# Expert routing phase: head scores kept in two slots that the selection works in place, with the score evacuation and the expert products reordered on TensorE and ScalarE

A Trainium2 kernel in raw Bass, reviewed for correctness before it was run.

## The reference

~~~python
import math
import jax, jax.numpy as jnp
from jax import lax
import numpy as np
D_MODEL = 1024
BATCH = 1
SEQ = 512
DEPTH = 1
HEAD_DIM = 64
ATTN_HEADS = 8
ATTN_KV_HEADS = 2
ATTN_WIDTH = ATTN_HEADS * HEAD_DIM
KV_WIDTH = ATTN_KV_HEADS * HEAD_DIM
WINDOW = 128
BLOCK = 128
RWKV_HEADS = 8
RWKV_WIDTH = RWKV_HEADS * HEAD_DIM
MIX_WIDTH = ATTN_WIDTH + RWKV_WIDTH
DECAY_LORA = 64
ICLR_LORA = 64
GATE_LORA = 128
ATTN_COLS = ATTN_WIDTH + 2 * KV_WIDTH
RWKV_COLS = 3 * RWKV_WIDTH + DECAY_LORA + ICLR_LORA + GATE_LORA
IN_COLS = ATTN_COLS + RWKV_COLS
PEER_HEADS = 8
PEER_NKEYS = 128
PEER_EXPERTS = PEER_NKEYS * PEER_NKEYS
PEER_QDIM = 256
PEER_HALF = PEER_QDIM // 2
PEER_TOPK = 16
PEER_CHUNK = 128
LN_EPS = 1e-5
GN_EPS = 64e-5
kernel_name = 'hymba_swa_sink_rwkv7_peer_deepnorm_adaln'
def _layer_norm(x, g, b):
    xf = x.astype(jnp.float32)
    mu = jnp.mean(xf, axis=-1, keepdims=True)
    var = jnp.mean(jnp.square(xf - mu), axis=-1, keepdims=True)
    return ((xf - mu) * lax.rsqrt(var + LN_EPS)).astype(x.dtype) * g + b
def _sliding_window_sink_attention(q, k, v, sink):
    B, S, H, Dh = q.shape
    KV = k.shape[2]
    G = H // KV
    NB = S // BLOCK
    qb = q.reshape(B, NB, BLOCK, KV, G, Dh)
    kb = k.reshape(B, NB, BLOCK, KV, Dh)
    vb = v.reshape(B, NB, BLOCK, KV, Dh)
    prev = lambda t: jnp.concatenate([jnp.zeros_like(t[:, :1]), t[:, :-1]], axis=1)
    kw = jnp.concatenate([prev(kb), kb], axis=2)
    vw = jnp.concatenate([prev(vb), vb], axis=2)
    s = jnp.einsum('bnqkgd,bnjkd->bnkgqj', qb, kw).astype(jnp.float32) * (Dh ** -0.5)
    qpos = jnp.arange(BLOCK)[:, None] + BLOCK
    kpos = jnp.arange(2 * BLOCK)[None, :]
    dist = qpos - kpos
    allowed = (dist >= 0) & (dist < WINDOW)
    valid = (jnp.arange(NB)[:, None] * BLOCK - BLOCK + kpos) >= 0
    mask = allowed[None, :, :] & valid[:, None, :]
    s = jnp.where(mask[None, :, None, None, :, :], s, -jnp.inf)
    sink_l = sink.astype(jnp.float32).reshape(KV, G)[None, None, :, :, None, None]
    m = jnp.maximum(jnp.max(s, axis=-1, keepdims=True), sink_l)
    p = jnp.exp(s - m)
    p = p / (jnp.sum(p, axis=-1, keepdims=True) + jnp.exp(sink_l - m))
    o = jnp.einsum('bnkgqj,bnjkd->bnqkgd', p.astype(v.dtype), vw)
    return o.reshape(B, S, H * Dh)
def _rwkv7_time_mix(p, mu, w0, w2, a0, a2, g2, k_k, k_a, r_k, lnx_g, lnx_b):
    B, S, _ = p.shape
    p_prev = jnp.pad(p, ((0, 0), (1, 0), (0, 0)))[:, :-1]
    p = p + (p_prev - p) * mu
    o0 = RWKV_WIDTH
    r = p[..., 0:o0]
    k = p[..., o0:2 * o0]
    v = p[..., 2 * o0:3 * o0]
    wd = p[..., 3 * o0:3 * o0 + DECAY_LORA]
    ad = p[..., 3 * o0 + DECAY_LORA:3 * o0 + DECAY_LORA + ICLR_LORA]
    gd = p[..., 3 * o0 + DECAY_LORA + ICLR_LORA:]
    w_log = -jax.nn.softplus(-(w0 + jnp.tanh(wd) @ w2)) - 0.5
    decay = jnp.exp(-jnp.exp(w_log.astype(jnp.float32)))
    a = jax.nn.sigmoid(a0 + ad @ a2)
    g = jax.nn.sigmoid(gd) @ g2
    hs = lambda t: t.reshape(B, S, RWKV_HEADS, HEAD_DIM)
    r, k, v, a, decay = hs(r), hs(k), hs(v), hs(a), hs(decay)
    kk = hs(k.reshape(B, S, RWKV_WIDTH) * k_k).astype(jnp.float32)
    kk = kk * lax.rsqrt(jnp.maximum(jnp.sum(kk * kk, axis=-1, keepdims=True), 1e-24))
    k = k * (1.0 + (a - 1.0) * hs(jnp.broadcast_to(k_a, (B, S, RWKV_WIDTH))))
    f32 = jnp.float32
    tm = lambda t: jnp.moveaxis(t.astype(f32), 1, 0)
    xs = (tm(r), tm(decay), tm(k), tm(v), tm(-kk), tm(kk * a.astype(f32)))
    def step(state, inp):
        r_t, w_t, k_t, v_t, na_t, b_t = inp
        sa = jnp.einsum('bhvk,bhk->bhv', state, na_t)
        state = state * w_t[:, :, None, :] + sa[..., None] * b_t[:, :, None, :] + v_t[..., None] * k_t[:, :, None, :]
        return state, jnp.einsum('bhvk,bhk->bhv', state, r_t)
    state0 = jnp.zeros((B, RWKV_HEADS, HEAD_DIM, HEAD_DIM), f32)
    _, ys = lax.scan(step, state0, xs)
    y = jnp.moveaxis(ys, 0, 1)
    mean = jnp.mean(y, axis=-1, keepdims=True)
    var = jnp.mean(jnp.square(y - mean), axis=-1, keepdims=True)
    y = ((y - mean) * lax.rsqrt(var + GN_EPS)).reshape(B, S, RWKV_WIDTH).astype(p.dtype) * lnx_g + lnx_b
    bonus = jnp.sum(r * k * r_k, axis=-1, keepdims=True) * v
    return (y + bonus.reshape(B, S, RWKV_WIDTH)) * g
def _peer(h, wq, subkeys, U, V):
    B, S, D = h.shape
    T = B * S
    hf = h.reshape(T, D)
    q = (hf @ wq).reshape(T, PEER_HEADS, 2, PEER_HALF)
    s = jnp.einsum('thcd,hcnd->thcn', q, subkeys).astype(jnp.float32)
    sv, si = lax.top_k(s, PEER_TOPK)
    cand = sv[:, :, 0, :, None] + sv[:, :, 1, None, :]
    cidx = si[:, :, 0, :, None] * PEER_NKEYS + si[:, :, 1, None, :]
    fv, fpos = lax.top_k(cand.reshape(T, PEER_HEADS, PEER_TOPK * PEER_TOPK), PEER_TOPK)
    fidx = jnp.take_along_axis(cidx.reshape(T, PEER_HEADS, PEER_TOPK * PEER_TOPK), fpos, axis=-1)
    gates = jax.nn.softmax(fv, axis=-1).astype(h.dtype)
    def chunk(args):
        xc, ic, gc = args
        u = jnp.take(U, ic, axis=0)
        act = jax.nn.gelu(jnp.einsum('chkd,cd->chk', u, xc), approximate=False)
        vv = jnp.take(V, ic, axis=0)
        return jnp.einsum('chk,chkd->cd', gc * act, vv)
    nc = T // PEER_CHUNK
    y = lax.map(chunk, (hf.reshape(nc, PEER_CHUNK, D),
                        fidx.reshape(nc, PEER_CHUNK, PEER_HEADS, PEER_TOPK),
                        gates.reshape(nc, PEER_CHUNK, PEER_HEADS, PEER_TOPK)))
    return y.reshape(B, S, D)
def setup_inputs(seed: int = 0) -> dict:
    key = jax.random.key(seed)
    ks = jax.random.split(key, 32)
    L, D = DEPTH, D_MODEL
    beta = (8.0 * DEPTH) ** -0.25
    nrm = lambda i, shape, sc: jax.random.normal(ks[i], shape, jnp.float32) * sc
    uni = lambda i, shape, lo, hi: jax.random.uniform(ks[i], shape, jnp.float32, lo, hi)
    return {
        'x': nrm(0, (BATCH, SEQ, D), 1.0),
        'c': nrm(1, (BATCH, D), 1.0),
        'ada_w': nrm(2, (L, D, 6 * D), 0.5 * D ** -0.5),
        'ada_b': nrm(3, (L, 6 * D), 0.02),
        'w_in': nrm(4, (L, D, IN_COLS), D ** -0.5),
        'attn_sink': nrm(5, (L, ATTN_HEADS), 1.0),
        'shift_mu': uni(6, (L, RWKV_COLS), 0.0, 1.0),
        'decay_w0': uni(7, (L, RWKV_WIDTH), -6.0, 1.0),
        'decay_w2': nrm(8, (L, DECAY_LORA, RWKV_WIDTH), 0.5 * DECAY_LORA ** -0.5),
        'iclr_a0': nrm(9, (L, RWKV_WIDTH), 0.5),
        'iclr_a2': nrm(10, (L, ICLR_LORA, RWKV_WIDTH), 0.5 * ICLR_LORA ** -0.5),
        'gate_g2': nrm(11, (L, GATE_LORA, RWKV_WIDTH), GATE_LORA ** -0.5),
        'k_k': 0.85 + nrm(12, (L, RWKV_WIDTH), 0.05),
        'k_a': 1.0 + nrm(13, (L, RWKV_WIDTH), 0.05),
        'r_k': nrm(14, (L, RWKV_HEADS, HEAD_DIM), 0.1),
        'lnx_g': 1.0 + nrm(15, (L, RWKV_WIDTH), 0.05),
        'lnx_b': nrm(16, (L, RWKV_WIDTH), 0.02),
        'w_out': nrm(17, (L, MIX_WIDTH, D), beta * MIX_WIDTH ** -0.5),
        'ln1_g': 1.0 + nrm(18, (L, D), 0.05),
        'ln1_b': nrm(19, (L, D), 0.02),
        'peer_wq': nrm(20, (L, D, PEER_HEADS * PEER_QDIM), D ** -0.5),
        'peer_subkeys': nrm(21, (L, PEER_HEADS, 2, PEER_NKEYS, PEER_HALF), PEER_HALF ** -0.5),
        'peer_u': nrm(22, (L, PEER_EXPERTS, D), D ** -0.5),
        'peer_v': nrm(23, (L, PEER_EXPERTS, D), beta),
        'ln2_g': 1.0 + nrm(24, (L, D), 0.05),
        'ln2_b': nrm(25, (L, D), 0.02),
    }
def reference(x, c, ada_w, ada_b, w_in, attn_sink, shift_mu, decay_w0, decay_w2, iclr_a0, iclr_a2,
              gate_g2, k_k, k_a, r_k, lnx_g, lnx_b, w_out, ln1_g, ln1_b, peer_wq, peer_subkeys,
              peer_u, peer_v, ln2_g, ln2_b):
    B, S, D = x.shape
    alpha = (2.0 * DEPTH) ** 0.25
    cs = jax.nn.silu(c)
    for l in range(DEPTH):
        mod = cs @ ada_w[l] + ada_b[l]
        sh1, sc1, gt1, sh2, sc2, gt2 = [m[:, None, :] for m in jnp.split(mod, 6, axis=-1)]
        h = x * (1.0 + sc1) + sh1
        proj = h @ w_in[l]
        q = proj[..., :ATTN_WIDTH].reshape(B, S, ATTN_HEADS, HEAD_DIM)
        k = proj[..., ATTN_WIDTH:ATTN_WIDTH + KV_WIDTH].reshape(B, S, ATTN_KV_HEADS, HEAD_DIM)
        v = proj[..., ATTN_WIDTH + KV_WIDTH:ATTN_COLS].reshape(B, S, ATTN_KV_HEADS, HEAD_DIM)
        y_attn = _sliding_window_sink_attention(q, k, v, attn_sink[l])
        y_rwkv = _rwkv7_time_mix(proj[..., ATTN_COLS:], shift_mu[l], decay_w0[l], decay_w2[l], iclr_a0[l],
                                 iclr_a2[l], gate_g2[l], k_k[l], k_a[l], r_k[l], lnx_g[l], lnx_b[l])
        y = jnp.concatenate([y_attn, y_rwkv], axis=-1) @ w_out[l]
        x = _layer_norm(alpha * x + gt1 * y, ln1_g[l], ln1_b[l])
        h = x * (1.0 + sc2) + sh2
        y = _peer(h, peer_wq[l], peer_subkeys[l], peer_u[l], peer_v[l])
        x = _layer_norm(alpha * x + gt2 * y, ln2_g[l], ln2_b[l])
    return x
_drawn_inputs = setup_inputs
def setup_inputs(seed=0):
    import zlib
    import numpy as np
    out = dict(_drawn_inputs(seed))
    spreads = {}
    factors = {'ada_b': 3.45,
     'attn_sink': 21.866,
     'decay_w2': 8.0,
     'iclr_a0': 3.979,
     'iclr_a2': 3.739,
     'k_k': 31.046,
     'k_a': 7.782,
     'r_k': 2.736,
     'lnx_g': 8.0,
     'lnx_b': 41.765,
     'ln2_b': 2.812}
    for name, (base, spread) in spreads.items():
        noise = np.random.default_rng([zlib.crc32(name.encode()), seed]).standard_normal(out[name].shape)
        drawn = base * np.exp(spread * noise) if base else spread * noise
        out[name] = __import__('jax').numpy.asarray(drawn.astype(out[name].dtype))
    for name, factor in factors.items():
        out[name] = (out[name] * factor).astype(out[name].dtype)
    return out
~~~

## The kernel before

This version passed the check below.

Parts that the change does not touch are left out, as marked.

~~~python
import concourse.bass as bass
from concourse import mybir
from contextlib import ExitStack
import math
D = 1024
T = 512
P = 128
KD = D // P
NT = T // P
HD = 64
HEADS = 8
PAIRS = HEADS // 2
ATTN_COLS = 768
RW_TILES = 14
CH = 64
NKEYS = 128
TOPK = 16
AHEAD = 6
START = 8
LN_EPS = 1e-5
GN_EPS = 64e-5
ALPHA = 2.0 ** 0.25
KAPPA = math.exp(-0.5)
NEG = -1.0e30
# ... lines 25 to 27 left out
ALU = mybir.AluOpType
ACT = mybir.ActivationFunctionType
AX = mybir.AxisListType
R_C, R_ADAB, R_MU, R_W0, R_A0, R_KK, R_KA, R_RK, R_LXG, R_LXB = 0, 8, 56, 70, 74, 78, 82, 86, 90, 94
N_ROWS = 98
class Tally:
# ... lines 34 to 38 left out
    def inc(self, ins):
        ins.then_inc(self.sem, 1)
        self.local += 1
        return ins
    def enter(self, i, per):
        self.base, self.local, self.loop = self.base + self.local, 0, (i, per)
    def leave(self, turns):
        assert self.local == self.loop[1], (self.local, self.loop[1])
        self.base, self.local, self.loop = self.base + turns * self.local, 0, None
# ... lines 48 to 52 left out
def hybrid_layer(nc, x, c, ada_w, ada_b, w_in, attn_sink, shift_mu, decay_w0, decay_w2, iclr_a0, iclr_a2,
# ... lines 54 to 56 left out
    with ctx:
        held, phase = [], [1]
        starters = (nc.sync, nc.scalar, nc.vector, nc.gpsimd, nc.tensor)
        def sem(name):
            held.append(nc.alloc_semaphore(f"{name}_{phase[0]}"))
# ... lines 62 to 68 left out
        def keep(name, shape, dt=F32):
            return ctx.enter_context(nc.sbuf_tensor(name, shape, dt))
        bank = ctx.enter_context(nc.psum_tensor("bank", [P, 8 * 512], F32))
# ... lines 72 to 78 left out
        x1_kept = nc.dram_tensor("x1_kept", [NT, P, D], F32, kind="Internal").ap()
        gates = nc.dram_tensor("gates", [P, T // TB, NKEYS, TB], F32, kind="Internal").ap()
        mix = ExitStack()
        mix.__enter__()
        def mk(name, shape, dt=F32):
            return mix.enter_context(nc.sbuf_tensor(name, shape, dt))
# ... lines 85 to 88 left out
        PM = mk("PM", [P, RW_TILES, T])
        yT = wide
        SW = yT[:, 0:4, :]
        CS = yT[:, 4:8, :]
        AI = mk("AI", [P, PAIRS, T])
        GG = mk("GG", [P, PAIRS, T])
        KN = mk("KN", [P, PAIRS, T])
        BO = mk("BO", [P, PAIRS, T])
        PL = mk("PL", [P, PAIRS, T // CH])
# ... lines 98 to 108 left out
        wq = [asked.enter_context(nc.sbuf_tensor(f"wq{c}", [P, KD, P], F32)) for c in range(2)]
        sk = [asked.enter_context(nc.sbuf_tensor(f"sk{c}", [P, P], F32)) for c in range(2)]
# ... lines 111 to 117 left out
def emit_projections(nc, banks, sem, v):
# ... lines 119 to 125 left out
    with ctx:
        def sb(name, shape, dt=F32):
            return ctx.enter_context(nc.sbuf_tensor(name, shape, dt))
# ... lines 129 to 139 left out
        PD = sb("PD", [P, PAIRS, T])
# ... lines 141 to 169 left out
        def _(sp):
            for name, src, n in (("c", c, 8), ("ada_b", ada_b, 48), ("mu", shift_mu, 14), ("w0", decay_w0, 4),
# ... lines 172 to 175 left out
                flat = src.rearrange("o h d -> (o h d)") if name == "rk" else src.rearrange("o n -> (o n)")
                sp.dma_start(rows[at:at + n, :], flat.rearrange("(n p) -> n p", p=P)).then_inc(rows_in, 16)
            for t in range(NT):
                if t >= 2:
# ... lines 180 to 192 left out
            for dst, m in ((gt1, 2), (gt2, 5)):
                sp.dma_start(dst[:, :], flat[m * D:(m + 1) * D].partition_broadcast(P)).then_inc(gb_in, 16)
            def weights(i, n):
                sp.wait_ge(proj_up, START + 2 * i + (n + 1))
# ... lines 197 to 267 left out
        def _(act):
# ... lines 269 to 286 left out
            for p in range(PAIRS):
                for j, (dst, row) in enumerate(((SW, R_W0), (AI, R_A0), (GG, None))):
# ... lines 289 to 291 left out
                    if row is None:
                        act.activation(dst[:, p, :], src, ACT.Copy).then_inc(z_used, 1)
                    else:
                        act.activation(dst[:, p, :], src, ACT.Sigmoid, bias=par[:, row + p:row + p + 1])\
# ... lines 296 to 427 left out
        def _(dve):
# ... lines 429 to 502 left out
            for p in range(PAIRS):
                dve.wait_ge(ss_up, START + p + 1)
                dve.tensor_scalar(PD[:, p, :], banks[4 + p % 2][:, :], 1e-24, None, ALU.max).then_inc(ss_max, 1)
            for p in range(PAIRS):
                dve.wait_ge(ss_root, START + p + 1)
# ... lines 508 to 536 left out
def emit_mixing(nc, banks, sem, v):
# ... lines 538 to 541 left out
    with ctx:
        def sb(name, shape, dt=F32):
            return ctx.enter_context(nc.sbuf_tensor(name, shape, dt))
        LV = 6
# ... lines 546 to 550 left out
        AR = sb("AR", [P, 2, 4, P])
        Bs, Ks, Vs = (sb(n, [P, 4, P]) for n in ("Bs", "Ks", "Vs"))
        BHs, KHs = (sb(n, [P, 4, P]) for n in ("BHs", "KHs"))
        RH = sb("RH", [P, 2, HEADS, HD])
        VT = sb("VT", [P, HEADS * HD])
        BH, KH = (sb(n, [P, 2, 4, P]) for n in ("BH", "KH"))
        BM, KM = (sb(n, [P, HEADS, 2, P]) for n in ("BM", "KM"))
        PT = sb("PT", [P, HEADS, 2, P])
        NL = [[PT[:, 4 * g + 2 * b:4 * g + 2 * b + 2, :, :].rearrange("p a b c -> p (a b) c") for b in range(2)]
              for g in range(2)]
        DD, DT, XX = ([sb(f"{n}{g}", [P, 4, P]) for g in range(2)] for n in ("DD", "DT", "XX"))
        WW = sb("WW", [P, 2, HEADS, HD])
        QT = sb("QT", [P, 4, P])
        GT, HS = (sb(n, [P, 2, 4, P]) for n in ("GT", "HS"))
        dPL = sb("dPL", [P, 2, 4, P])
        S = [sb(f"S{c}", [P, 4, P]) for c in range(2)]
# ... lines 567 to 569 left out
        SC = KM[:, :, :, :].rearrange("p h u k -> p h (u k)")
        mx, nm, es, rs = (sb(n, [P, HEADS]) for n in ("mx", "nm", "es", "rs"))
        ON = sb("ON", [P, HEADS * HD])
# ... lines 573 to 580 left out
        def waits(eng, n):
            def now(name, k=1, per=1):
                eng.wait_ge(ev[name], START + n * per + k)
            def before(name, per=1):
                eng.wait_ge(ev[name], START + n * per)
            return now, before
        def cols(n):
# ... lines 588 to 596 left out
        def _(pool):
# ... lines 598 to 620 left out
            for s in S:
                step(pool.memset(s[:, :, :], 0.0))
            pool.tensor_scalar(mean2[:, :], diag2[:, :], 1.0 / HD, None, ALU.mult).then_inc(ev["ready"], 1)
            with pool.Fori(0, NT) as n:
                now, before = waits(pool, n)
# ... lines 626 to 711 left out
        def _(pe):
            pe.wait_ge(ev["ready"], START + 1)
            with pe.Fori(0, NT) as n:
# ... lines 715 to 807 left out
                for c in range(2):
# ... lines 809 to 819 left out
                    for p in range(4):
                        last = pe.matmul(banks[c][:, p * P:(p + 1) * P], GT[:, c, p, :], S[c][:, p, :],
                                         start=True, stop=True)
                    last.then_inc(ev["st"], 1)
                now("qks", 2, 2)
                now("hc", 2, 2)
# ... lines 826 to 860 left out
        def _(dve):
# ... lines 862 to 865 left out
            with dve.Fori(0, NT) as n:
# ... lines 867 to 871 left out
                dve.tensor_copy(Ks[:, :, :], PM[:, 4:8, cols(n)]).then_inc(ev["bks"], 1)
                def mask(bank, dst, name, g, e):
                    dve.tensor_tensor(dst[:, 4 * g + e:4 * g + e + 3:2, :, :].rearrange("p h u t -> p h (u t)"),
                                      banks[bank][:, :].rearrange("p (h u) -> p h u", h=2),
                                      masks[:, :, :].rearrange("p u t -> p (u t)").unsqueeze(1)
                                      .broadcast_to([P, 2, 2 * P]), ALU.mult).then_inc(ev[name], 1)
                before("y")
                for g in range(2):
# ... lines 880 to 923 left out
                now("va")
                dve.tensor_scalar(Yv[:, :, :], four(banks[5][:, :]), GN_EPS, None, ALU.add).then_inc(ev["vac"], 1)
                for g in range(2):
                    for e in range(2):
# ... lines 928 to 953 left out
                dve.tensor_tensor(ON[:, :].rearrange("p (h d) -> p h d", h=HEADS),
                                  banks[6][:, :].rearrange("p (h d) -> p h d", h=HEADS),
                                  rs[:, :].unsqueeze(2).broadcast_to([P, HEADS, HD]), ALU.mult)\
                    .then_inc(ev["oc"], 1)
                chain.leave(NT)
TB = 32
class Norm:
# ... lines 961 to 965 left out
    def moments(self, dve, step, t, tile):
# ... lines 967 to 969 left out
        step(dve.bn_aggr(out=self.mv[t % 2][:, :], in_=self.stats[t % 2][:, :, :].rearrange("p a b -> p (a b)")))
        return dve.tensor_scalar(self.sd[t % 2][:, :], self.mv[t % 2][:, 1:2], LN_EPS, None, ALU.add)
    def root(self, act, t):
        return act.activation(self.sd[t % 2][:, :], self.sd[t % 2][:, :], ACT.Sqrt)
# ... lines 974 to 980 left out
def expert_rows(experts):
    return experts[0].rearrange("(i j) d -> i j d", j=NKEYS)
def emit_mix_out(nc, banks, sem, v):
    (x, w_out, ln1_g, ln1_b, ident, mod, gt1, yT, x1_kept, h2, hh, hl, peer_wq, peer_subkeys, peer_u, wq, sk,
# ... lines 985 to 987 left out
    with ctx:
        def sb(name, shape, dt=F32):
            return ctx.enter_context(nc.sbuf_tensor(name, shape, dt))
# ... lines 991 to 1004 left out
        def _(sp):
# ... lines 1006 to 1008 left out
            sp.dma_start(xs[:, :, :], x[0].rearrange("(t p) d -> p t d", p=P)).then_inc(xs_in, 16)
            for dst, src in ((lg, ln1_g), (lb, ln1_b)):
                sp.dma_start(dst[:, :], src.rearrange("o n -> (o n)").partition_broadcast(P)).then_inc(ln_in, 16)
            for c in range(2):
                sp.dma_start(wq[c][:, :, :], query_weights(peer_wq)[:, :, c * P:(c + 1) * P]).then_inc(asked_in, 16)
# ... lines 1014 to 1023 left out
        def _(pe):
            def turn(t):
                pe.wait_ge(x1_up, START + t + 1)
                for h in range(2):
# ... lines 1028 to 1031 left out
            for t in range(NT):
# ... lines 1033 to 1041 left out
                if t >= 1:
                    if t >= 3:
                        pe.wait_ge(h_up, START + 8 * (t - 2))
                    turn(t - 1)
            pe.wait_ge(h_up, START + 8 * (NT - 2))
            turn(NT - 1)
        def split(dve, t):
            cols = slice(t * P, (t + 1) * P)
# ... lines 1050 to 1096 left out
class ExpertScores:
    def __init__(self, nc, sb, sem, prefix, banks, ident, hh, hl, ring, peer_u, urows):
# ... lines 1099 to 1103 left out
        self.u_in = [sem(f"{prefix}u_in{s}") for s in range(4)]
        self.turned, self.uh_up, self.uraw_up, self.ul_up, self.a_up, self.gelu_up = (
            sem(prefix + n) for n in ("turned", "uh_up", "uraw_up", "ul_up", "a_up", "gelu_up"))
        self.src = expert_rows(peer_u)
    def load(self, sp, i, s, tile):
        sp.dma_start(self.u[s][:, :], self.src[:, tile, :]).then_inc(self.u_in[s], 16)
    def turn(self, pe, i, s):
        pe.wait_ge(self.u_in[s], START + 16 * i)
        for h in range(2):
            pe.wait_ge(self.uraw_up, START + 8 * i + (2 * s + h - 1))
            for k in range(4):
                last = pe.transpose(self.banks[2 + h][:, k * P:(k + 1) * P],
                                    self.u[s][:, (4 * h + k) * P:(4 * h + k + 1) * P], self.ident[:, :])
            last.then_inc(self.turned, 1)
    def product(self, pe, i, s, part=None):
        bank, uh, ul = self.banks[s % 2], self.uh[s % 2], self.ul[s % 2]
        if part in (None, 0):
            pe.wait_ge(self.uh_up, START + 8 * i + 2 * s + 2)
            pe.wait_ge(self.gelu_up, START + 4 * i + (s - 1))
        steps = [(uh, k, self.hh) for k in range(KD)] + [(uh, k, self.hl) for k in range(KD)]
        steps = [x for pair in zip(steps[:KD], steps[KD:]) for x in pair] + [(ul, k, self.hh) for k in range(KD)]
        for n in range(3 * KD) if part is None else range(3 * part, 3 * part + 3):
            if n == 2 * KD:
                pe.wait_ge(self.ul_up, START + 4 * i + s + 1)
            u, k, h = steps[n]
            last = pe.matmul(bank[:, :], u[:, k, :], h[:, k, :], start=(n == 0), stop=(n == 3 * KD - 1))
        if part in (None, KD - 1):
            last.then_inc(self.a_up, 1)
    def evacuate(self, act, i, s):
        act.wait_ge(self.a_up, START + 4 * i + (s - 1))
        for h in range(2):
            act.wait_ge(self.turned, START + 8 * i + 2 * s + h + 1)
            act.activation(self.uh[s % 2][:, 4 * h:4 * h + 4, :],
                           self.banks[2 + h][:, :].rearrange("p (k e) -> p k e", k=4), ACT.Copy)\
# ... lines 1138 to 1151 left out
        act.activation(self.ring[:, slot, :], self.banks[s % 2][:, :], ACT.Gelu).then_inc(self.gelu_up, 1)
def emit_routing(nc, banks, sem, v):
    peer_wq, peer_subkeys, peer_u, ident, h2, hh, hl, ring, gates, wq, sk, urows = (
        v[n] for n in ("peer_wq", "peer_subkeys", "peer_u", "ident", "h2", "hh", "hl", "ring", "gates", "wq", "sk",
                       "urows"))
    ctx = ExitStack()
    with ctx:
        def sb(name, shape, dt=F32):
            return ctx.enter_context(nc.sbuf_tensor(name, shape, dt))
        FV, IS, JS = (sb(n, [P, NT, HEADS, TOPK]) for n in ("FV", "IS", "JS"))
        skT = [sb(f"skT{c}", [P, P]) for c in range(2)]
        q2 = [sb(f"q2{c}", [P, T]) for c in range(2)]
        SS = sb("SS", [P, HEADS, 2, NT, NKEYS])
        st = sb("st", [P, 8, NKEYS])
        st2 = sb("st2", [P, 8, NKEYS])
        cand, cand2 = (m[:, :, :].rearrange("p (t a) (c b) -> p t (a c) b", t=NT, b=TOPK) for m in (st, st2))
        sv = sb("sv", [P, 8, TOPK])
        si = sb("si", [P, 8, TOPK], U32)
        sif = sb("sif", [P, 8, TOPK])
        fv = sb("fv", [P, NT, TOPK])
        fp = sb("fp", [P, NT, TOPK], U32)
        fa = [sb(f"fa{c}", [P, NT * TOPK], U32) for c in range(2)]
        ff = [sb(f"ff{c}", [P, NT * TOPK]) for c in range(2)]
        iota = sb("iota", [P, P])
        iota16 = iota[:, 0:TOPK]
        passed = sem("passed")
        gatepost = sb("gatepost", [P, 1])
        tot = sb("tot", [P, NT, HEADS])
        SLOTS = 4
        turned = [m.rearrange("p u n -> p (u n)") for m in (st[:, 0:4, :], st[:, 4:8, :], st2[:, 0:4, :])]
        OI, OJ = ([h2[:, SLOTS * j + q, :].rearrange("p (t n) -> p t n", t=4) for q in range(SLOTS)]
                  for j in range(2))
        stage = [SS[:, 4 * b:4 * b + 4, :, :, :].rearrange("p h c t n -> p (h c t n)")
                 .rearrange("p (j t) -> p j t", t=TB) for b in range(2)]
        less_up, exp_up, gate_up, t_up, t_out = (
            sem(n) for n in ("less_up", "exp_up4", "gate_up4", "t_up4", "t_out4"))
        ones_up, hot, spread, staged, p_soft = sem("ones_up"), sem("hot"), sem("spread"), sem("staged"), sem("p_soft")
        sent = [sem(f"sent{b}") for b in range(2)]
        HT = HEADS // 2
        QB = TB // 4
        BS = T // TB // (4 * (AHEAD - HT))
        assert BS * 4 * (AHEAD - HT) * TB == T and BS % 2 == 0
        scores = ExpertScores(nc, sb, sem, "r_", banks, ident, hh, hl, ring, peer_u, urows)
        wq_in = [sem(f"wq_in{c}") for c in range(2)]
        sk_in = [sem(f"sk_in{c}") for c in range(2)]
        q_up, q_out, k_up, k_out, s_up, s_out = (sem(n) for n in ("q_up", "q_out", "k_up", "k_out", "s_up", "s_out"))
        iota_up, p_dve = sem("iota_up"), sem("p_dve4")
        nc.all_engine_barrier()
        block = ctx.enter_context(nc.Block())
        @block.sync
        def _(sp):
            wv, kv = query_weights(peer_wq), subkey_rows(peer_subkeys)
            with sp.Fori(0, HT) as i:
                for s in range(4):
                    if s % 2 == 0:
                        h, nxt = 2 * i + s // 2, (2 * i + (s // 2 + 1)) % HEADS
                        for c in range(2):
                            sp.wait_ge(q_up, START + 2 * h + (c + 1))
# ... lines 1210 to 1212 left out
                            sp.dma_start(sk[c][:, :],
                                         kv[:, bass.ds(2 * nxt + c, 1), :].rearrange("n o d -> n (o d)"))\
                                .then_inc(sk_in[c], 16)
                    sp.wait_ge(scores.turned, START + 8 * i + (2 * s + 2))
                    scores.load(sp, i + 1, s, bass.ds(4 * (i + 1) + s, 1))
            with sp.Fori(HT, AHEAD) as i:
                for s in range(4):
                    for o in range(BS):
                        n = BS * (4 * (i - HT) + s) + o
                        sp.wait_ge(staged, START + QB * (n + 1))
                        sp.dma_start(gates[:, bass.ds(n, 1), :, :].rearrange("p o j t -> p (o j t)"),
                                     stage[o % 2].rearrange("p j t -> p (j t)")).then_inc(sent[o % 2], 16)
                    sp.wait_ge(scores.turned, START + 8 * i + (2 * s + 2))
                    scores.load(sp, i + 1, s, bass.ds(4 * (i + 1) + s, 1))
            for b in range(2):
                sp.wait_ge(sent[b], START + 16 * (T // TB // 2))
                sp.wait_ge(wq_in[b], START + 16 * HEADS)
                sp.wait_ge(sk_in[b], START + 16 * HEADS)
            for s in range(4):
                sp.wait_ge(scores.u_in[s], START + 16 * AHEAD)
        @block.gpsimd
        def _(pool):
# ... lines 1235 to 1239 left out
            with pool.Fori(HT, AHEAD) as i:
                for s in range(4):
                    for q in range(BS * QB):
                        n = BS * QB * (4 * (i - HT) + s) + q
                        pool.wait_ge(ones_up, START + n + 1)
                        pool.sem_inc(passed, 1)
                        pool.tensor_tensor(OJ[q % SLOTS], OJ[q % SLOTS],
                                           turned[2][:, bass.ds(4 * n, 4)].unsqueeze(2).broadcast_to([P, 4, P]),
                                           ALU.mult).then_inc(hot, 1)
                        if q == BS * QB // 2:
                            scores.remainder(pool, i, s)
        @block.tensor
        def _(pe):
            with pe.Fori(0, HT) as i:
                scores.turn(pe, i, 0)
                for s in range(4):
                    if s % 2:
                        if s < 3:
                            scores.turn(pe, i, s + 1)
                        scores.product(pe, i, s)
                        continue
                    h = 2 * i + s // 2
                    for c in range(2):
                        pe.wait_ge(wq_in[c], START + 16 * h)
                        pe.wait_ge(q_out, START + 2 * h)
                        for k in range(KD):
                            last = pe.matmul(banks[4 + c][:, :], wq[c][:, k, :], h2[:, k, :], start=(k == 0),
                                             stop=(k == KD - 1))
                        last.then_inc(q_up, 1)
                        pe.wait_ge(sk_in[c], START + 16 * h)
                        pe.wait_ge(k_out, START + 2 * h + c)
                        pe.transpose(banks[6][:, c * P:(c + 1) * P], sk[c][:, :], ident[:, :]).then_inc(k_up, 1)
                    if s < 3:
                        scores.turn(pe, i, s + 1)
                    for c in range(2):
                        pe.wait_ge(q_out, START + 2 * h + (c + 1))
                        pe.wait_ge(k_out, START + 2 * h + (c + 1))
                        pe.wait_ge(s_out, START + 2 * h + c)
                        for t in range(NT):
                            last = pe.matmul(banks[7][:, t * P:(t + 1) * P], q2[c][:, t * P:(t + 1) * P],
                                             skT[c][:, :], start=True, stop=True)
                        last.then_inc(s_up, 1)
                        if c == 0:
                            scores.product(pe, i, s)
            for j, src in enumerate((IS, JS, FV)):
                pe.wait_ge(less_up, START + 1)
                if j == 2:
                    pe.wait_ge(gate_up, START + 1)
                for t in range(NT):
                    last = pe.transpose(banks[4 + j][:, t * P:(t + 1) * P],
                                        src[:, t, :, :].rearrange("p h k -> p (h k)"), ident[:, :])
                last.then_inc(t_up, 1)
            pe.wait_ge(t_out, START + 3)
            with pe.Fori(HT, AHEAD) as i:
                scores.turn(pe, i, 0)
                for s in range(4):
                    for q in range(BS * QB):
# ... lines 1297 to 1302 left out
                        if q % 2:
                            scores.product(pe, i, s, q // 2)
                        if q == BS * QB // 2 and s < 3:
                            scores.turn(pe, i, s + 1)
        @block.scalar
        def _(act):
            with act.Fori(0, HT) as i:
                scores.evacuate(act, i, 0)
                for s in range(4):
                    h = 2 * i + s // 2
                    if s % 2 == 0:
                        for c in range(2):
                            act.wait_ge(q_up, START + 2 * h + (c + 1))
                            act.wait_ge(s_up, START + 2 * h)
                            act.activation(q2[c][:, :], banks[4 + c][:, :], ACT.Copy).then_inc(q_out, 1)
                            act.wait_ge(k_up, START + 2 * h + (c + 1))
                            act.activation(skT[c][:, :], banks[6][:, c * P:(c + 1) * P], ACT.Copy)\
                                .then_inc(k_out, 1)
                    if s < 3:
                        scores.evacuate(act, i, s + 1)
                    if s % 2 == 0:
                        for c in range(2):
                            act.wait_ge(s_up, START + 2 * h + (c + 1))
                            act.activation(SS[:, bass.ds(h, 1), c, :, :].rearrange("p o t n -> p (o t n)"),
                                           banks[7][:, :], ACT.Copy).then_inc(s_out, 1)
                    scores.gelu(act, i, s, bass.ds(4 * i + s, 1))
            act.wait_ge(less_up, START + 1)
            act.activation(FV[:, :, :, :], FV[:, :, :, :], ACT.Exp).then_inc(exp_up, 1)
            for j in range(3):
                act.wait_ge(t_up, START + j + 1)
                act.activation(turned[j][:, :], banks[4 + j][:, :], ACT.Copy).then_inc(t_out, 1)
            with act.Fori(HT, AHEAD) as i:
                scores.evacuate(act, i, 0)
                for s in range(4):
                    for q in range(BS * QB):
                        o = q // QB
                        if q % QB == 0:
                            act.wait_ge(sent[o % 2], START + 16 * ((BS // 2) * (4 * (i - HT) + s) + o // 2))
                        act.wait_ge(spread, START + BS * QB * (4 * (i - HT) + s) + (q + 1))
                        act.activation(stage[o % 2][:, :, 4 * (q % QB):4 * (q % QB) + 4],
                                       banks[4 + q % 4][:, :].rearrange("p (t j) -> p j t", t=4), ACT.Copy)\
                            .then_inc(staged, 1)
                        if q == BS * QB // 2 and s < 3:
                            scores.evacuate(act, i, s + 1)
                    scores.gelu(act, i, s, bass.ds(4 * i + s, 1))
        @block.vector
        def _(dve):
            per = 16
            chain = Tally(p_dve)
            dve.wait_ge(iota_up, START + 1)
            with dve.Fori(0, HEADS) as h:
                chain.enter(h, per)
                step = stepper(dve, chain)
                def settled(ins):
                    step(ins)
                    dve.tensor_copy(gatepost[:, :], iota16[:, 0:1])
                def best16(src, spare, vals, places, n):
                    for u in range(n):
                        last = dve.max(vals[:, u, 0:8], src[u])
                    settled(last)
                    for u in range(n):
                        last = dve.max_index(places[:, u, 0:8], vals[:, u, 0:8], src[u])
                    for u in range(n):
                        last = dve.match_replace(spare[u], vals[:, u, 0:8], src[u], -3.0e38)
                    settled(last)
                    for u in range(n):
                        last = dve.max(vals[:, u, 8:16], spare[u])
                    settled(last)
                    for u in range(n):
                        last = dve.max_index(places[:, u, 8:16], vals[:, u, 8:16], spare[u])
                    settled(last)
                dve.wait_ge(s_out, START + 2 * h + 2)
                settled(dve.tensor_copy(st[:, :, :], SS[:, bass.ds(h, 1), :, :, :]
                                        .rearrange("p o c t n -> p (o c t) n")))
                best16([st[:, u, :] for u in range(8)], [st2[:, u, :] for u in range(8)], sv, si, 8)
                dve.tensor_copy(sif[:, :, :], si[:, :, :])
                settled(dve.tensor_tensor(cand[:, :, :, :], sv[:, 0:4, :].unsqueeze(3).broadcast_to([P, NT, TOPK, TOPK]),
                                       sv[:, 4:8, :].unsqueeze(2).broadcast_to([P, NT, TOPK, TOPK]), ALU.add))
                flat = [[m[:, t, :, :].rearrange("p a b -> p (a b)") for t in range(NT)] for m in (cand, cand2)]
                best16(flat[0], flat[1], fv, fp, NT)
                dve.tensor_copy(FV[:, :, bass.ds(h, 1), :].rearrange("p t o k -> p t (o k)"), fv[:, :, :])
                fpf = fp[:, :, :].rearrange("p t k -> p (t k)")
                dve.tensor_scalar(fa[0][:, :], fpf, 4, None, ALU.logical_shift_right)
                step(dve.tensor_scalar(fa[1][:, :], fpf, 15, None, ALU.bitwise_and))
                dve.tensor_copy(ff[0][:, :], fa[0][:, :])
                step(dve.tensor_copy(ff[1][:, :], fa[1][:, :]))
                for c, work, dst in ((0, cand, IS), (1, cand2, JS)):
                    one = work[:, :, :, :].rearrange("p t k a -> p (t k) a")
                    last = dve.tensor_tensor(one, ff[c][:, :].unsqueeze(2).broadcast_to([P, NT * TOPK, TOPK]),
                                      iota16[:, :].unsqueeze(1).broadcast_to([P, NT * TOPK, TOPK]), ALU.is_equal)
                step(last)
                emit_pick(dve, step, cand, cand2, sif, IS, JS, h)
                assert chain.local == per, chain.local
                chain.leave(HEADS)
            soft = stepper(dve, Tally(p_soft))
            top = FV[:, :, :, :].rearrange("p t h k -> p (t h) k")
            heads = NT * HEADS
            soft(dve.tensor_copy(tot[:, :, :], FV[:, :, :, 0]))
            flat = tot[:, :, :].rearrange("p t h -> p (t h)")
            dve.tensor_tensor(top, top, flat.unsqueeze(2).broadcast_to([P, heads, TOPK]), ALU.subtract)\
                .then_inc(less_up, 1)
            dve.wait_ge(exp_up, START + 1)
            soft(dve.tensor_reduce(flat, top, AX.X, ALU.add))
            soft(dve.reciprocal(flat, flat))
            dve.tensor_tensor(top, top, flat.unsqueeze(2).broadcast_to([P, heads, TOPK]), ALU.mult)\
                .then_inc(gate_up, 1)
            dve.wait_ge(t_out, START + 3)
            with dve.Fori(0, T // (4 * SLOTS)) as g:
                for q in range(SLOTS):
                    dve.wait_ge(spread, START + SLOTS * g + (q - 3))
                    dve.tensor_tensor(OI[q], iota[:, :].unsqueeze(1).broadcast_to([P, 4, P]),
                                      turned[0][:, bass.ds(4 * SLOTS * g + 4 * q, 4)].unsqueeze(2)
                                      .broadcast_to([P, 4, P]), ALU.is_equal)
                    dve.tensor_tensor(OJ[q], iota[:, :].unsqueeze(1).broadcast_to([P, 4, P]),
                                      turned[1][:, bass.ds(4 * SLOTS * g + 4 * q, 4)].unsqueeze(2)
                                      .broadcast_to([P, 4, P]), ALU.is_equal).then_inc(ones_up, 1)
def emit_pick(dve, step, cand, cand2, sif, IS, JS, h):
    step(dve.tensor_tensor(cand[:, :, :, :], cand[:, :, :, :],
                           sif[:, 0:4, :].unsqueeze(2).broadcast_to([P, NT, TOPK, TOPK]), ALU.mult))
    step(dve.tensor_tensor(cand2[:, :, :, :], cand2[:, :, :, :],
                           sif[:, 4:8, :].unsqueeze(2).broadcast_to([P, NT, TOPK, TOPK]), ALU.mult))
    for work, dst in ((cand, IS), (cand2, JS)):
        last = dve.tensor_reduce(dst[:, :, bass.ds(h, 1), :].rearrange("p t o k -> p t (o k)"),
                                 work[:, :, :, :], AX.X, ALU.add)
    step(last)
def emit_experts(nc, bank, banks, sem, v):
    urows, peer_u, peer_v, ln2_g, ln2_b, ident, hh, hl, ring, gates, x1_kept, gt2, out = (
        v[n] for n in ("urows", "peer_u", "peer_v", "ln2_g", "ln2_b", "ident", "hh", "hl", "ring", "gates", "x1_kept", "gt2", "out"))
    acc = v["acc"]
    ctx = ExitStack()
    with ctx:
        def sb(name, shape, dt=F32):
            return ctx.enter_context(nc.sbuf_tensor(name, shape, dt))
# ... lines 1436 to 1447 left out
        IT = NKEYS // 4
        MAIN = IT - AHEAD
# ... lines 1450 to 1456 left out
        block = ctx.enter_context(nc.Block())
        def load_v(sp, s, turn):
            sp.dma_start(vraw[s][:, :], vsrc[:, bass.ds(4 * turn + s, 1), :].rearrange("i o d -> i (o d)"))\
                .then_inc(v_in[s], 16)
        def load_g(sp, q, turn):
            sp.dma_start(gt[q][:, :, :, :], gates[:, :, bass.ds(4 * turn + 2 * q, 2), :]).then_inc(g_in[q], 16)
        @block.sync
        def _(sp):
# ... lines 1465 to 1468 left out
            def loads(i, with_u):
                def u(s):
                    if with_u:
                        sp.wait_ge(scores.turned, START + 8 * i + 2 * s + 2)
                        scores.load(sp, i, s, bass.ds(4 * ((i + AHEAD + 1) % IT) + s, 1))
                for s in (0, 1):
# ... lines 1475 to 1499 left out
            sp.wait_ge(w_up, START + 8 * IT + 4)
            for dst, src in ((lg, ln2_g), (lb, ln2_b)):
                sp.dma_start(dst, src.rearrange("o n -> (o n)").partition_broadcast(P)).then_inc(ln_in, 16)
            for t in range(NT):
                sp.wait_ge(x2_up, START + t + 1)
# ... lines 1505 to 1515 left out
        def _(pool):
            pool.memset(acc[:, :, :], 0.0).then_inc(zeroed, 1)
            def rest(i, q, n, done):
                v_ready(pool, i, q, ahead=(done is not None and q == 0))
                if done is not None:
                    pool.wait_ge(y_up, START + done)
                for k in range(2):
                    pool.wait_ge(vh_up, START + 2 * n + (k + 1))
                    pool.tensor_tensor(vl[q][:, k, :], vraw[2 * q + k][:, :], vh[q][:, k, :].bitcast(F32),
                                       ALU.subtract).then_inc(vl_up, 1)
            rest(0, 0, 0, None)
            def turn(i, with_u):
                if with_u:
                    scores.remainder(pool, i, 0)
# ... lines 1530 to 1536 left out
            with pool.Fori(0, MAIN) as i:
                turn(i, True)
            with pool.Fori(MAIN, IT) as i:
                turn(i, False)
            for t in range(NT):
                if t == 0:
# ... lines 1543 to 1546 left out
        def _(act):
            def rounded(i, q, done):
                v_ready(act, i, q, ahead=(done is not None and q == 0))
                if done is not None:
                    act.wait_ge(y_up, START + done)
                for k in range(2):
                    act.activation(vh[q][:, k, :], vraw[2 * q + k][:, :], ACT.Copy).then_inc(vh_up, 1)
            rounded(0, 0, None)
            def turn(i, with_u):
                def gelu(s):
                    if with_u:
# ... lines 1558 to 1572 left out
            with act.Fori(0, MAIN) as i:
                turn(i, True)
            with act.Fori(MAIN, IT) as i:
                turn(i, False)
            for t in range(NT):
                act.wait_ge(var_up, START + t + 1)
                norm.root(act, t).then_inc(root_up, 1)
        @block.tensor
        def _(pe):
            def unit(i, q, t):
# ... lines 1583 to 1595 left out
                last.then_inc(y_up, 1)
            def turn(i, with_u):
                for s in range(4):
                    if with_u:
                        scores.turn(pe, i, s)
                    unit(i, s // 2, 2 * (s % 2))
                    unit(i, s // 2, 2 * (s % 2) + 1)
                    if with_u:
                        scores.product(pe, i, s)
            with pe.Fori(0, MAIN) as i:
                turn(i, True)
            with pe.Fori(MAIN, IT) as i:
                turn(i, False)
        @block.vector
        def _(dve):
# ... lines 1611 to 1623 left out
            for t in range(NT):
                gated(0, 0, 0, t, slice(0, 2), 0)
            def turn(i):
                for q in range(2):
                    for t in range(NT):
# ... lines 1629 to 1664 left out
_INS = ["x", "c", "ada_w", "ada_b", "w_in", "attn_sink", "shift_mu", "decay_w0", "decay_w2", "iclr_a0", "iclr_a2",
        "gate_g2", "k_k", "k_a", "r_k", "lnx_g", "lnx_b", "w_out", "ln1_g", "ln1_b", "peer_wq", "peer_subkeys",
        "peer_u", "peer_v", "ln2_g", "ln2_b"]
def kernel(**inputs):
# ... lines 1669 to 1673 left out
    for name in _INS:
        a = np.ascontiguousarray(inputs[name])
        arrays["in_" + name] = a
        args.append(nc.dram_tensor("in_" + name, a.shape, mybir.dt.from_np(a.dtype), kind="ExternalInput").ap())
    args.append(nc.dram_tensor("out_x", (1, T, D), F32, kind="ExternalOutput").ap())
# ... lines 1679 to 1682 left out
~~~

## The change

The routing phase used to keep the scores of all eight heads in SS, and VectorE copied each head into st before it searched for the top sixteen. Now ScalarE writes each head's scores into one of two slots of SS, and VectorE searches and builds candidates in that slot directly, so the copy disappears; one step of the pick is dropped too. A new semaphore, picked, returns a slot to ScalarE when a head is finished. The second score product also moves ahead of the expert product, and both score evacuations move ahead of `evacuate(s + 1)`, so that VectorE gets its scores sooner.

~~~diff
--- before.py
+++ after.py
@@ -1160,12 +1160,13 @@
             return ctx.enter_context(nc.sbuf_tensor(name, shape, dt))
         FV, IS, JS = (sb(n, [P, NT, HEADS, TOPK]) for n in ("FV", "IS", "JS"))
         skT = [sb(f"skT{c}", [P, P]) for c in range(2)]
         q2 = [sb(f"q2{c}", [P, T]) for c in range(2)]
-        SS = sb("SS", [P, HEADS, 2, NT, NKEYS])
-        st = sb("st", [P, 8, NKEYS])
+        SS = sb("SS", [P, 8, 8, NKEYS])
+        last3 = sb("last3", [P, 8, NKEYS])
         st2 = sb("st2", [P, 8, NKEYS])
-        cand, cand2 = (m[:, :, :].rearrange("p (t a) (c b) -> p t (a c) b", t=NT, b=TOPK) for m in (st, st2))
+        cands = [SS[:, k].rearrange("p (t a) (c b) -> p t (a c) b", t=NT, b=TOPK) for k in range(2)]
+        cand2 = st2[:, :, :].rearrange("p (t a) (c b) -> p t (a c) b", t=NT, b=TOPK)
         sv = sb("sv", [P, 8, TOPK])
         si = sb("si", [P, 8, TOPK], U32)
         sif = sb("sif", [P, 8, TOPK])
         fv = sb("fv", [P, NT, TOPK])
@@ -1177,15 +1178,17 @@
         passed = sem("passed")
         gatepost = sb("gatepost", [P, 1])
         tot = sb("tot", [P, NT, HEADS])
         SLOTS = 4
-        turned = [m.rearrange("p u n -> p (u n)") for m in (st[:, 0:4, :], st[:, 4:8, :], st2[:, 0:4, :])]
+        turned = [m.rearrange("p u n -> p (u n)") for m in (last3[:, 0:4, :], last3[:, 4:8, :],
+                                                                    st2[:, 0:4, :])]
         OI, OJ = ([h2[:, SLOTS * j + q, :].rearrange("p (t n) -> p t n", t=4) for q in range(SLOTS)]
                   for j in range(2))
-        stage = [SS[:, 4 * b:4 * b + 4, :, :, :].rearrange("p h c t n -> p (h c t n)")
+        stage = [SS[:, 4 * b:4 * b + 4, :, :].rearrange("p h t n -> p (h t n)")
                  .rearrange("p (j t) -> p j t", t=TB) for b in range(2)]
         less_up, exp_up, gate_up, t_up, t_out = (
             sem(n) for n in ("less_up", "exp_up4", "gate_up4", "t_up4", "t_out4"))
+        picked = sem("picked")
         ones_up, hot, spread, staged, p_soft = sem("ones_up"), sem("hot"), sem("spread"), sem("staged"), sem("p_soft")
         sent = [sem(f"sent{b}") for b in range(2)]
         HT = HEADS // 2
         QB = TB // 4
@@ -1268,10 +1271,8 @@
                         last.then_inc(q_up, 1)
                         pe.wait_ge(sk_in[c], START + 16 * h)
                         pe.wait_ge(k_out, START + 2 * h + c)
                         pe.transpose(banks[6][:, c * P:(c + 1) * P], sk[c][:, :], ident[:, :]).then_inc(k_up, 1)
-                    if s < 3:
-                        scores.turn(pe, i, s + 1)
                     for c in range(2):
                         pe.wait_ge(q_out, START + 2 * h + (c + 1))
                         pe.wait_ge(k_out, START + 2 * h + (c + 1))
                         pe.wait_ge(s_out, START + 2 * h + c)
@@ -1279,9 +1280,10 @@
                             last = pe.matmul(banks[7][:, t * P:(t + 1) * P], q2[c][:, t * P:(t + 1) * P],
                                              skT[c][:, :], start=True, stop=True)
                         last.then_inc(s_up, 1)
                         if c == 0:
-                            scores.product(pe, i, s)
+                            scores.turn(pe, i, s + 1)
+                    scores.product(pe, i, s)
             for j, src in enumerate((IS, JS, FV)):
                 pe.wait_ge(less_up, START + 1)
                 if j == 2:
                     pe.wait_ge(gate_up, START + 1)
@@ -1317,15 +1319,15 @@
                             act.activation(q2[c][:, :], banks[4 + c][:, :], ACT.Copy).then_inc(q_out, 1)
                             act.wait_ge(k_up, START + 2 * h + (c + 1))
                             act.activation(skT[c][:, :], banks[6][:, c * P:(c + 1) * P], ACT.Copy)\
                                 .then_inc(k_out, 1)
+                        for c in range(2):
+                            act.wait_ge(s_up, START + 2 * h + (c + 1))
+                            act.wait_ge(picked, START + h - 1)
+                            act.activation(SS[:, s // 2, 4 * c:4 * c + 4, :].rearrange("p t n -> p (t n)"),
+                                           banks[7][:, :], ACT.Copy).then_inc(s_out, 1)
                     if s < 3:
                         scores.evacuate(act, i, s + 1)
-                    if s % 2 == 0:
-                        for c in range(2):
-                            act.wait_ge(s_up, START + 2 * h + (c + 1))
-                            act.activation(SS[:, bass.ds(h, 1), c, :, :].rearrange("p o t n -> p (o t n)"),
-                                           banks[7][:, :], ACT.Copy).then_inc(s_out, 1)
                     scores.gelu(act, i, s, bass.ds(4 * i + s, 1))
             act.wait_ge(less_up, START + 1)
             act.activation(FV[:, :, :, :], FV[:, :, :, :], ACT.Exp).then_inc(exp_up, 1)
             for j in range(3):
@@ -1346,13 +1348,13 @@
                             scores.evacuate(act, i, s + 1)
                     scores.gelu(act, i, s, bass.ds(4 * i + s, 1))
         @block.vector
         def _(dve):
-            per = 16
+            per = 14
             chain = Tally(p_dve)
             dve.wait_ge(iota_up, START + 1)
-            with dve.Fori(0, HEADS) as h:
-                chain.enter(h, per)
+            with dve.Fori(0, HEADS // 2) as g:
+                chain.enter(g, 2 * per)
                 step = stepper(dve, chain)
                 def settled(ins):
                     step(ins)
                     dve.tensor_copy(gatepost[:, :], iota16[:, 0:1])
@@ -1370,31 +1372,33 @@
                     settled(last)
                     for u in range(n):
                         last = dve.max_index(places[:, u, 8:16], vals[:, u, 8:16], spare[u])
                     settled(last)
-                dve.wait_ge(s_out, START + 2 * h + 2)
-                settled(dve.tensor_copy(st[:, :, :], SS[:, bass.ds(h, 1), :, :, :]
-                                        .rearrange("p o c t n -> p (o c t) n")))
-                best16([st[:, u, :] for u in range(8)], [st2[:, u, :] for u in range(8)], sv, si, 8)
-                dve.tensor_copy(sif[:, :, :], si[:, :, :])
-                settled(dve.tensor_tensor(cand[:, :, :, :], sv[:, 0:4, :].unsqueeze(3).broadcast_to([P, NT, TOPK, TOPK]),
-                                       sv[:, 4:8, :].unsqueeze(2).broadcast_to([P, NT, TOPK, TOPK]), ALU.add))
-                flat = [[m[:, t, :, :].rearrange("p a b -> p (a b)") for t in range(NT)] for m in (cand, cand2)]
-                best16(flat[0], flat[1], fv, fp, NT)
-                dve.tensor_copy(FV[:, :, bass.ds(h, 1), :].rearrange("p t o k -> p t (o k)"), fv[:, :, :])
-                fpf = fp[:, :, :].rearrange("p t k -> p (t k)")
-                dve.tensor_scalar(fa[0][:, :], fpf, 4, None, ALU.logical_shift_right)
-                step(dve.tensor_scalar(fa[1][:, :], fpf, 15, None, ALU.bitwise_and))
-                dve.tensor_copy(ff[0][:, :], fa[0][:, :])
-                step(dve.tensor_copy(ff[1][:, :], fa[1][:, :]))
-                for c, work, dst in ((0, cand, IS), (1, cand2, JS)):
-                    one = work[:, :, :, :].rearrange("p t k a -> p (t k) a")
-                    last = dve.tensor_tensor(one, ff[c][:, :].unsqueeze(2).broadcast_to([P, NT * TOPK, TOPK]),
-                                      iota16[:, :].unsqueeze(1).broadcast_to([P, NT * TOPK, TOPK]), ALU.is_equal)
-                step(last)
-                emit_pick(dve, step, cand, cand2, sif, IS, JS, h)
-                assert chain.local == per, chain.local
-                chain.leave(HEADS)
+                for k in range(2):
+                    h, st, cand = 2 * g + k, SS[:, k], cands[k]
+                    dve.wait_ge(s_out, START + 2 * h + 2)
+                    dve.tensor_copy(gatepost[:, :], iota16[:, 0:1])
+                    best16([st[:, u, :] for u in range(8)], [st2[:, u, :] for u in range(8)], sv, si, 8)
+                    dve.tensor_copy(sif[:, :, :], si[:, :, :])
+                    settled(dve.tensor_tensor(cand[:, :, :, :], sv[:, 0:4, :].unsqueeze(3).broadcast_to([P, NT, TOPK, TOPK]),
+                                           sv[:, 4:8, :].unsqueeze(2).broadcast_to([P, NT, TOPK, TOPK]), ALU.add))
+                    flat = [[m[:, t, :, :].rearrange("p a b -> p (a b)") for t in range(NT)] for m in (cand, cand2)]
+                    best16(flat[0], flat[1], fv, fp, NT)
+                    dve.tensor_copy(FV[:, :, bass.ds(h, 1), :].rearrange("p t o k -> p t (o k)"), fv[:, :, :])
+                    fpf = fp[:, :, :].rearrange("p t k -> p (t k)")
+                    dve.tensor_scalar(fa[0][:, :], fpf, 4, None, ALU.logical_shift_right)
+                    step(dve.tensor_scalar(fa[1][:, :], fpf, 15, None, ALU.bitwise_and))
+                    dve.tensor_copy(ff[0][:, :], fa[0][:, :])
+                    step(dve.tensor_copy(ff[1][:, :], fa[1][:, :]))
+                    for c, work, dst in ((0, cand, IS), (1, cand2, JS)):
+                        one = work[:, :, :, :].rearrange("p t k a -> p (t k) a")
+                        last = dve.tensor_tensor(one, ff[c][:, :].unsqueeze(2).broadcast_to([P, NT * TOPK, TOPK]),
+                                          iota16[:, :].unsqueeze(1).broadcast_to([P, NT * TOPK, TOPK]), ALU.is_equal)
+                    step(last)
+                    emit_pick(dve, step, cand, cand2, sif, IS, JS, h)
+                    dve.sem_inc(picked, 1)
+                assert chain.local == 2 * per, chain.local
+                chain.leave(HEADS // 2)
             soft = stepper(dve, Tally(p_soft))
             top = FV[:, :, :, :].rearrange("p t h k -> p (t h) k")
             heads = NT * HEADS
             soft(dve.tensor_copy(tot[:, :, :], FV[:, :, :, 0]))
@@ -1416,10 +1420,10 @@
                     dve.tensor_tensor(OJ[q], iota[:, :].unsqueeze(1).broadcast_to([P, 4, P]),
                                       turned[1][:, bass.ds(4 * SLOTS * g + 4 * q, 4)].unsqueeze(2)
                                       .broadcast_to([P, 4, P]), ALU.is_equal).then_inc(ones_up, 1)
 def emit_pick(dve, step, cand, cand2, sif, IS, JS, h):
-    step(dve.tensor_tensor(cand[:, :, :, :], cand[:, :, :, :],
-                           sif[:, 0:4, :].unsqueeze(2).broadcast_to([P, NT, TOPK, TOPK]), ALU.mult))
+    dve.tensor_tensor(cand[:, :, :, :], cand[:, :, :, :],
+                      sif[:, 0:4, :].unsqueeze(2).broadcast_to([P, NT, TOPK, TOPK]), ALU.mult)
     step(dve.tensor_tensor(cand2[:, :, :, :], cand2[:, :, :, :],
                            sif[:, 4:8, :].unsqueeze(2).broadcast_to([P, NT, TOPK, TOPK]), ALU.mult))
     for work, dst in ((cand, IS), (cand2, JS)):
         last = dve.tensor_reduce(dst[:, :, bass.ds(h, 1), :].rearrange("p t o k -> p t (o k)"),
~~~

## The check

The check is the build for the chip, then a run in the instruction-level simulator with its race detector on. The run must end, and the outputs must be finite and agree with the reference within bounds. The ways it can end:

A. it passes
B. a data race: two accesses to the same memory (SBUF, PSUM or DRAM) that nothing orders, a PSUM bank conflict among them
C. a semaphore race: a wait that different increments can meet, or an increment or clear that is not ordered with a wait and can change what the wait sees
D. deadlock or hang: instructions wait on each other for ever, whether the build finds the cycle, the simulator stops, or the run times out
E. NaN or inf turns up in an output or on the way
F. wrong values: finite, but they differ from the reference by more than the check allows
G. a read of memory that was never written or still holds another tile's data, or an access out of bounds
H. the build refuses the kernel: no space, an operand or instruction that the hardware rules do not allow, or a check of the builder such as low-precision accumulation
I. the chip stops the program with an error

## The review, before the run

**Slot reuse in SS.** This is the main new hazard.
- ScalarE writes `SS[:, s // 2, 4 * c:4 * c + 4, :]` for head h = 2i + s//2. VectorE reads and overwrites `SS[:, k]` for h = 2g + k. Both use slot h % 2.
- Before writing head h, ScalarE waits `picked >= START + h - 1`. VectorE adds one per head, so that value means heads 0 to h-2 are done, and h-2 was the slot's last user. Heads 0 and 1 need 7 and 8, which the start value already meets. Head 7 needs six increments out of eight.
- In the other direction, VectorE waits `s_out >= START + 2 * h + 2`, which covers both halves.

**Is `dve.sem_inc(picked, 1)` a completion signal?** The PSUM page of the Trainium skill warns that an increment on a bare sequencer instruction does not wait for the engine. Here it follows `step(last)` in `emit_pick`. The step increments `p_dve` on the second reduce and then waits for that count. Earlier VectorE instructions complete in order before it; the old kernel relied on this too, for example stepping only the second `is_equal`. The form also matches the existing `pool.sem_inc(passed, 1)` after a wait. This place deserves the least trust, but the wait closes it.

**Tally counts.** The old 16 steps lose the copy into st and the first multiply, leaving 14. That is 4 (best16) + 1 (cand add) + 4 (best16) + 2 (fa, ff) + 1 (is_equal) + 2 (pick). Two heads per trip give 28, which matches `chain.enter(g, 2 * per)` and the assert. `leave(HEADS // 2)` gives 112, the right total.

**Dropped step in `emit_pick`.** The two multiplies touch cand and cand2 separately and only share the read of sif. The step after the second precedes both reduces, so no same-engine read-after-write is left without a wait.

**In-place work.** The cand add overwrites the scores only after best16's last settled `max_index`. Scratch st2, sv, si and gatepost are reused across heads behind the final step of the previous head. The gatepost copy after the `s_out` wait writes nothing that others read.

**Deadlock, TensorE against ScalarE, s even.**
- TensorE issues the queries and key transposes, score c=0, `turn(s+1)`, score c=1, then `product(s)`.
- ScalarE issues q2 and skT, the SS copies for c=0 and c=1, `evacuate(s+1)`, then `gelu(s)`.
- Score c=1 needs `s_out` 2h+1, which needs only score c=0 and picked. VectorE's head h-2 needs `s_out` 2h-2, which is older, so there is no cycle.
- `turn(s+1)` needs `evacuate(s)`. That is done before the loop for s=0, and at s=1 for s=2.
- `evacuate(s+1)` needs `turn(s+1)`, already issued, and `a_up` for product s-1, already done.
- `product(s)` needs `evacuate(s)` and `gelu(s-2)`, both earlier on ScalarE.
- For odd s, `turn(2)` needs `evacuate(1)`, which follows the s=0 copies. This works.
- The sync queue's `turned`, `q_up` and `k_up` waits are met in the same order as before.

**PSUM.** Bank 7 is rewritten only after `s_out` 2h + c. Banks 0 to 3 keep their explicit `uraw_up` and `gelu_up` waits, and banks 4 to 6 are unchanged.

**Aliases.**
- `turned[0:2]` move to last3, fully written from banks 4 and 5 before use.
- `turned[2]` stays in st2. It is written after gate_up, when all heads are finished.
- stage covers SS as 4·8·128 = 4096 = 128·32 per half. Its first write follows `less_up`, so it cannot meet the selection.

**Shapes and space.** SS remains 8192 floats per partition and last3 replaces st, so SBUF use does not grow. Index u = 4c + t equals the old (c t) order. The rearranges still merge, because a steps 128 and c steps 16 over 8. `SS[:, k]` indexes a tensor partially, a small build risk.

**Numerics.** Scores and arithmetic are the same; only the copy is gone.

Chances: A 87, B 4, C 2, D 3, E 0.5, F 1.5, G 0.5, H 1, I 0.5.
Forecast: A

## The result

The version passed the check.

## Which parts matter

Each of these was run through the same check:

- the change without its part at lines 1283 to 1327 (from `scores.product(pe, i, s)`) of the kernel before: was refused by the build ("IndexError: too many indices for AP: access pattern is 4-dimensional, but 5 were indexed /   line 1682, in kernel: hybrid_layer(nc, *args) /   line 113, in hybrid_layer: emit_routing(nc, banks, sem, locals())")

## Why

The check passed. The one run with a part left out settles a single point, named below. The rest follows from the printed code.

**Two slots in SS.**
- ScalarE writes head h, with h = 2i + s // 2, into `SS[:, s // 2, 4 * c:4 * c + 4, :]`. VectorE works on `SS[:, k]` for h = 2g + k. Both use slot h mod 2.
- Before the write stands `act.wait_ge(picked, START + h - 1)`, and VectorE adds one per head. The value START + h - 1 means heads 0 to h-2 are finished, and head h-2 was the last user of the slot.
- Waiting for START + h - 2 would let ScalarE write while head h-2 is still searched in place, which is a race. START + h would be safe but would wait for head h-1 and lose the second slot's benefit. Neither was run.
- The other direction is held by `dve.wait_ge(s_out, START + 2 * h + 2)`, since there are two increments per head.

**The increment itself.** `dve.sem_inc(picked, 1)` sits on no compute instruction. It comes after `emit_pick`, whose last statement is `step(last)` on the second reduce. If `step` waits for its own count, as its use implies, the head's work is complete by then. The body of `stepper` is among the lines left out. Without that last step the increment could come before the reduces finish (not run).

**Working in place.** The scores in `st` are last read by `match_replace` in the first `best16`, and that is settled before the add into `cand` overwrites them. `emit_pick` loses one step: its two multiplies write different buffers, and the step after the second precedes both reduces.

**Step count.** One head has 4 + 1 + 4 + 2 + 1 + 2 = 14 steps, so two heads make 28. `assert chain.local == 2 * per` checks this at build, and the build went through.

**What moved to last3.** `stage[0]` covers `SS[:, 0:4]`, which holds both slots. In the last loop ScalarE writes `stage` while VectorE still reads `turned[0]` and `turned[1]`. Leaving those two in a slot of SS would have let staging overwrite them (not run). `last3` has the size of the old `st`, and SS stays at 8192 floats per partition. The first write to `stage` comes after `act.wait_ge(less_up, START + 1)`, and `less_up` is raised after all heads.

**Order of TensorE and ScalarE, for even s.**
- TensorE issues score c=0, then `turn(s + 1)`, then score c=1, then `product(s)`. ScalarE issues the query and key copies, both SS copies, `evacuate(s + 1)`, then `gelu(s)`.
- Score c=1 waits for the SS copy of c=0. On ScalarE that copy stands before `evacuate(s + 1)` and needs score c=0, which TensorE issued earlier, and the `picked` count, which VectorE raises after waiting, of TensorE and ScalarE, only for `s_out` of older heads.
- `turn(s + 1)` waits for the `uraw_up` counts of tile s. The instruction that raises them is among the lines left out. If it is in `evacuate(s)`, it stands earlier on ScalarE: before the loop over s for s=0, and at s=1 for s=2.
- `evacuate(s + 1)` waits for product s-1 and for `turn(s + 1)`. TensorE reaches both without needing that evacuation.
- Among the waits that are printed, none leads back to itself, and the run ended.

**The part left out.** With the old code kept at lines 1283 to 1327 the build stopped with "IndexError: too many indices for AP: access pattern is 4-dimensional, but 5 were indexed". The old ScalarE copy, `SS[:, bass.ds(h, 1), c, :, :]`, does not fit the four-dimensional SS. So the copy must change with the shape. The run never reached the simulator, so it says nothing about whether the `picked` wait or the new order is needed.

## On a chip

The simulator pass does not show that `dve.sem_inc(picked, 1)` follows the finished work on a chip. The PSUM page of the Trainium skill says that an increment on a sequencer instruction is no completion signal, so safety rests on the wait inside `step`, whose body is not shown. No chip run is shown.

## The review in hindsight

The forecast was right. The step that decided it was the slot count: START + h - 1 "means heads 0 to h-2 are done, and h-2 was the slot's last user", joined with the `s_out` wait for the other direction. The review then worked out the 14 steps and found no cycle between TensorE and ScalarE; the build's assert and the run agree with both.

It rightly gave the bare `sem_inc` the least trust. Its sentence that the step "then waits for that count" is stated as fact, although `stepper` is not printed. That is an inference from how `step` is used, and it should have been marked as one.

It noted that `turned[0:2]` move to `last3` without saying why they must: `stage[0]` covers both slots of SS while VectorE still reads `turned`. This did not affect the outcome.

## What to carry to other kernels

When a per-item buffer shrinks to n slots, find the slot's last user and check that the writer's wait counts exactly up to it, and that the reader's wait counts all of the writer's parts. A return signal on a sequencer instruction is not by itself a completion signal, as the PSUM page of the Trainium skill explains: check which wait for the finished compute work stands before it, or attach the increment to the last compute instruction, as that page advises. When a buffer changes shape, find every index into it, since one old index was enough for the build to refuse the kernel here.
